# A change to a kernel

A Trainium2 kernel in raw Bass. Each change is traced through the code before it is run; then its result is given, and at the end why.

## The inputs

From the reference program:

~~~python
D_MODEL = 1024
BATCH = 1
SEQ = 256
DEPTH = 4
CTX_LEN = 256
GRID_W = 64
N_MIXERS = 3
WIDTH = D_MODEL
POOL_WINDOWS = (2, 4, 8, 16)
N_POOL_GROUPS = 4
POOL_GROUP = WIDTH // N_POOL_GROUPS
HEAD_DIM = 64
N_HEADS = WIDTH // HEAD_DIM
WIN_ROWS_MAX = 8
WIN_COLS = 16
CONV_WIDTH = 3
EPS = 1e-6
N_POOL_LAYERS = (DEPTH + 2) // 3
N_NA_LAYERS = (DEPTH + 1) // 3
N_CONV_LAYERS = DEPTH // 3
DEPTH_2 = 2
CHUNK = 64
D_HEAD = 64
QBLOCK = 128
ROPE_THETA = 10000.0
A_HEADS = 4
A_DV = 2 * D_HEAD
B_HEADS = 8
B_LOOKBACK = 8
B_BAND = (B_LOOKBACK + 1) * CHUNK
B_MAX_REL = 256
B_REL_SIZE = CHUNK + B_MAX_REL
C_HEADS = 4
C_DV = 2 * D_HEAD
N_BRANCH = 3
D_FF = 2816
A_QK = A_HEADS * 2 * D_HEAD
A_V = A_HEADS * A_DV
B_QKV = B_HEADS * D_HEAD
C_QK = C_HEADS * D_HEAD
C_V = C_HEADS * C_DV
SPLITS = (A_QK, A_QK, A_V, B_QKV, B_QKV, B_QKV, C_QK, C_QK, C_V, C_V, N_BRANCH * D_MODEL)
IN_COLS = sum(SPLITS)
_drawn_inputs = setup_inputs
def setup_inputs(seed=0):
    out = dict(first_inputs(seed))
    for name, value in second_inputs(seed + 1).items():
        if name != "x":
            out[name + "_2"] = value
    return out
def setup_inputs(seed=0):
    import zlib
    import numpy as np
    out = dict(_drawn_inputs(seed))
    spreads = {}
    factors = {'norm_g': 2.746,
     'na_rpb': 8.0,
     'conv_db': 8.0,
     'ffn1_norm_2': 3.905,
     'a_q_norm_2': 7.157,
     'a_k_norm_2': 6.998,
     'a_lambda_k1_2': 3.426,
     'a_subln_2': 13.165,
     'b_q_norm_2': 8.0,
     'b_k_norm_2': 8.0,
     'c_out_norm_2': 6.845,
     'ffn2_norm_2': 3.981,
     'b_rel_bias_2': 3.465}
    for name, (base, spread) in spreads.items():
        noise = np.random.default_rng([zlib.crc32(name.encode()), seed]).standard_normal(out[name].shape)
        drawn = base * np.exp(spread * noise) if base else spread * noise
        out[name] = __import__('jax').numpy.asarray(drawn.astype(out[name].dtype))
    for name, factor in factors.items():
        out[name] = (out[name] * factor).astype(out[name].dtype)
    return out
~~~

## The kernel

This version passes the check below. Parts that the changes do not touch are left out, as marked.

~~~python
from contextlib import ExitStack
import concourse.bass as bass
from concourse import mybir
F32 = mybir.dt.float32
F32R = mybir.dt.float32r
ALU = mybir.AluOpType
ACT = mybir.ActivationFunctionType
AX = mybir.AxisListType
P = 128
D = 1024
SEQ = 256
NT = SEQ // P
KC = D // P
EPS = 1e-6
DEPTH = 4
HD = 64
# ... lines 17 to 23 left out
IN_COLS = 7680
# ... lines 25 to 27 left out
LAM_INIT = (0.8 - 0.6, 0.8 - 0.6 * 0.7408182206817179)
SLOTS = 8
SLOT = 1024
# ... lines 31 to 37 stand in the diff
ADA_SUMMED = (4, 6, 8) + tuple(range(10, DEPTH * ADA_COLS))
def ada_sent(stage, g):
    places = ADA_AT.get(stage, {})
    return [a for at, a in places.items()
            if min(at + (4 if any(at - 6 < p < at for p in places) else 2), GN[stage] - 1) == g]
C_COND, C_FFN1, C_MIX, C_FFN2, C_PSCALE, C_DW, C_DB, C_ADAB, C_NORMG = 0, 16, 32, 48, 64, 80, 104, 112, 208
NCOL = 240
AQ, AK, AV, BQ, BK, BV, CQ, CK, CV, CG, GATES = 0, 512, 1024, 1536, 2048, 2560, 3072, 3328, 3584, 4096, 4608
NA_COLS, NA_CTX, CTX_RES = 4096, 8192, 12288
POOL_TOKENS, POOL_GATE = 2048, 4096
# ... lines 48 to 83 left out
def conditions(a):
    return 2 if a < ADA_COLS + 4 else 1
def ada_of(stage, n):
    return {g - 4 * n: a for g, a in ADA_AT.get(stage, {}).items() if g // 4 == n}
class Signal:
    def __init__(self, sem, name, marks):
        self.sem, self.name, self.n, self.marks = sem, name, 0, marks
    def one(self, what):
        self.n += 1
        self.marks[self.name, what] = self.n
        return 1
    def count(self, what):
        return self.marks.get((self.name, what), 1)
def on(base, step, i):
    return base if i is None else i * step + base
def free(ap, dims, at=0):
    return bass.AP(ap.tensor, ap.offset + at, [list(ap.ap[0])] + [list(d) for d in dims])
def program(nc, I, out, marks):
    na_rows = nc.dram_tensor("na_rows", (GRID_W, NA_ROW), F32, kind="Internal").ap()
    rel_rows = nc.dram_tensor("rel_rows", (LAYERS, P, REL_PITCH), F32, kind="Internal").ap()
    with ExitStack() as ctx:
        def sb(name, shape, dt=F32):
            return ctx.enter_context(nc.sbuf_tensor(name, shape, dt))
        def sem(name):
            return ctx.enter_context(nc.semaphore(name))
# ... lines 109 to 113 left out
        x_res = sb("x_res", [P, NT, D])
        proj = sb("proj", [P, NT * IN_COLS])
        bias = sb("bias", [P, 3072])
        pt = sb("pt", [P, 2048])
        ident = sb("ident", [P, P])
        diag_mask = sb("diag_mask", [P, 2 * P])
        na_mask = sb("na_mask", [P, SEQ])
        cols = sb("cols", [P, NCOL])
        mods = sb("mods", [P, DEPTH * 24, 2])
        gains = sb("gains", [P, DEPTH, 2, KC])
        cond = sb("cond", [P, KC, 32])
# ... lines 125 to 136 left out
        proj_r = nc.alloc_sbuf_tensor_at("proj_r", [P, NT * IN_COLS], F32R, offset=nc.lookup_mloc(proj).addr)
        ps = ctx.enter_context(nc.psum_tensor("ps", [P, 8, 512], F32))
        raw_in = [sem(f"raw_in{s}") for s in range(SLOTS)]
        ada_in = [[sem(f"ada_in{u}{k}") for k in range(4)] for u in range(2)]
        ada_used, ada_turned, ada_read = sem("ada_used"), sem("ada_turned"), sem("ada_read")
        ada_part, ada_totalled = sem("ada_part"), sem("ada_totalled")
        hi_done = sem("hi_done")
# ... lines 144 to 150 stand in the diff
        table_in = sem("table_in")
        final_gain_in = sem("final_gain_in")
        decay_in = sem("decay_in")
        out_done = sem("out_done")
        pe_done, act_done, dve_done = sem("pe_done"), sem("act_done"), sem("dve_done")
        pe_s, act_s, dve_s, part_s = (Signal(x, n, marks) for x, n in ((pe_done, "pe"), (act_done, "act"), (dve_done, "dve"), (ada_part, "part")))
        def reads(b, i=None):
            return on(b // 2 + 2, 1, i)
# ... lines 159 to 165 stand in the diff
            return (pt[:, 0:1024], pt[:, 1024:2048], bias[:, 2048:3072], free(proj[:, 0:1], [[1, 1024]], 14336))[k]
        def ada_sum(a, c, dims, at=0):
            return free(full[:, 0:1], dims, (c if conditions(a) > 1 else a % 2) * 512 + at)
# ... lines 169 to 192 left out
        def na_rows_of(u, dims, at=0):
# ... lines 194 to 245 left out
        def head_rope(m, half=None):
            at, n = ((0, HD) if half is None else (NT * HD + half * 32, 32))
            return free(qt[:, 0:1, 0:1], [[HD, NT], [0, 8], [1, n]], 20 * SEQ + m * 256 + at)
        def plain_rope(half=None):
# ... lines 250 to 262 left out
        def _(sp):
            sent = [0]
            def send(src, dst_shape, i=None):
                g = sent[0]
                slot, prev = g % SLOTS, g - SLOTS
                if prev >= 0:
                    sp.wait_ge(group_used, on(prev + 1, 8, i))
                dst = free(raw[:, slot, 0:1], dst_shape)
# ... lines 271 to 284 stand in the diff
                                  [[NA_ROW - 1, GRID_W], [RPB_C, 4], [1, GRID_W]])
                    sp.dma_start(free(bias[64 * rq:64 * rq + 64, 0:1], [[64, 4], [1, GRID_W]],
                                      (hp % 2) * 1024 + h * 512 + t * 256), src).then_inc(bias_in[hp % 2], 16)
            def narrow(w, blocks, nw, stage=None, prev=None, order=None):
                v = w.rearrange("(c p) n -> p c n", p=P)
                def groups(n0, n, i=None):
                    for j in range(n * 4):
                        b = on(n0 + j // 4, 2, i)
                        c = (j % 4) * 2
                        send(v[:, c:c + 2, bass.ds(b * nw, nw)], [[nw, 2], [1, nw]], i)
                if stage:
# ... lines 296 to 305 stand in the diff
                                x_made(sp, prev, 1, nb)
                            if prev == "p0_out":
                                sp.wait_ge(scratch_in, 16)
                                load_bias(0)
                                load_bias(1)
                        for a in ada_sent(stage, g):
                            ada_weights(a)
# ... lines 313 to 331 left out
            def send_table(dst, src):
                sp.dma_start(dst, src).then_inc(table_in, 16)
            def tables_of(l, part):
# ... lines 335 to 340 left out
                if part == 1:
# ... lines 342 to 344 left out
                    if l == 0:
                        sp.wait_ge(rel_in, 16 * 2 * LAYERS)
# ... lines 347 to 353 left out
            def keep_rel(l):
                for o, n in ((0, REL_ROW), (REL_ROW, REL_PITCH - REL_ROW)):
                    sp.dma_start(rel_rows[l, :, o:o + n], bass.AP(I["rel"].tensor, l * REL_ROW, [[0, P], [1, n]])).then_inc(rel_in, 16)
            def pool_weights(j, stage, prev=None):
                narrow(I["pool_w_in"][j], 4, 512, stage, prev, POOL_ORDER)
                grp = I["pool_w_grp"][j].rearrange("g (c p) n -> p g c n", p=P)
# ... lines 360 to 369 stand in the diff
                if j < 6:
                    sp.wait_ge(dve_done, dve_s.count(("na_l", 2 * j + 1)))
                    load_bias(j + 2)
                send(I["na_w_out"][0][j * P:(j + 1) * P, :], [[1, D]])
                if j in (1, 3):
                    keep_rel(j // 2)
            narrow(I["conv_w_in"][0], 8, 512, "cv_in", "na_out", CV_ORDER)
# ... lines 377 to 402 left out
            for t in range(NT):
                for nb in range(2):
                    half = slice(nb * 512, (nb + 1) * 512)
                    x_made(sp, last_sum, t, nb)
                    sp.dma_start(tile_rows[:, t, half], x_res[:, t, half]).then_inc(out_done, 16)
            sp.wait_ge(out_done, 64)
        @block.gpsimd
        def _(pool):
# ... lines 411 to 414 left out
                                   ALU.subtract).then_inc(lo_done, 1)
            def masked(hp):
# ... lines 417 to 423 stand in the diff
                    pool.wait_ge(const_in, 64)
                    masked(0)
# ... lines 426 to 436 left out
        def _(act):
            parts = [0]
            def split(n, i=None):
                for _ in range(n):
                    s = parts[0]
                    g = s
                    if g >= GROUPS:
                        return
                    act.wait_ge(raw_in[g % SLOTS], on(16 * (g // SLOTS + 1), 16, i))
                    act.activation(w_hi[:, g % SLOTS, :], raw[:, g % SLOTS, :],
                                   ACT.Copy).then_inc(hi_done, 1)
# ... lines 448 to 467 stand in the diff
                               scale=1.0 / D).then_inc(act_done, act_s.one(("rms", key, t)))
            def stream(t):
                return x_res[:, t, :] if t < NT else free(proj[:, 0:1], [[1, D]], CTX_RES + (t - NT) * D)
            def rms_halves(key, prev, t, ahead=0):
# ... lines 472 to 479 left out
                act.activation(rstat[:, t:t + 1], stat[:, 2 * t + 1:2 * t + 2], ACT.Sqrt, bias=stat[:, 8 + t:9 + t],
                               scale=1.0 / D).then_inc(act_done, act_s.one(("rms", key, t)))
            def rows_normed(key, t):
                act.wait_ge(dve_done, dve_s.count(("rinv", key, t)))
                act.activation(pj(t * D, D, D, t=0), stream(t), ACT.Copy, scale=rstat[:, t:t + 1]).then_inc(act_done, act_s.one(("xn", key, t)))
# ... lines 485 to 487 left out
            def gained(key, t, u, l):
                n = KC // units_of(t)
                act.wait_ge(pe_done, pe_s.count(("tp", key, t, u)))
                for f in range(u * n, (u + 1) * n):
                    v = ps[:, turn_bank(key, t, u), (f % n) * P:(f % n + 1) * P]
                    last = act.activation(v, v, ACT.Identity, scale=gains[:, l, t // 2, f:f + 1],
                                          bias=mods[:, 24 * l + f, t // 2:t // 2 + 1])
                last.then_inc(act_done, act_s.one(("full", key, t, u)))
            def high_of_tile(key, t, prev=None, half=None, some=None, by_act=()):
                n = KC // units_of(t)
                for u in some or (range(units_of(t)) if half is None else units_of_half(t, half)):
                    if u in by_act:
                        act.wait_ge(act_done, act_s.count(("full", key, t, u)))
                    else:
                        act.wait_ge(dve_done, dve_s.count(("full", key, t, u)))
                    tile_free(prev, t)
                    act.activation(xt_hi[t // 2][:, u * n:(u + 1) * n, (t % 2) * P:(t % 2 + 1) * P],
                                   ps[:, turn_bank(key, t, u), 0:n * P].rearrange("p (c n) -> p c n", c=n),
                                   ACT.Copy).then_inc(act_done, act_s.one(("xhi", key, t, u)))
# ... lines 507 to 514 left out
            def after_gated(key, prev, tiles, k):
# ... lines 516 to 521 left out
                act.wait_ge(dve_done, dve_s.count(("gains", l, 1 if l < 2 else 0)))
# ... lines 523 to 528 left out
                if tiles > NT:
                    split(1)
                    act.wait_ge(dve_done, dve_s.count(("gains", 1, 1)))
# ... lines 532 to 762 left out
            def mix(l):
# ... lines 764 to 800 left out
                def y_square(i):
                    act.wait_ge(pe_done, pe_s.count(("ao", l, i)))
                    act.activation(free(proj[:, 0:1], [[P, 2], [IN_COLS, 2], [1, P]], BV + (i - 8) * 256),
                                   ps[:, 7, :].rearrange("p (h t n) -> p h t n", h=2, t=2),
                                   ACT.Square).then_inc(act_done, act_s.one(("yc_sq", l, i)))
# ... lines 806 to 818 left out
                for G in range(60):
# ... lines 820 to 846 left out
                    if G == 33:
                        probabilities(MIX_SOFT - 1)
                        act.activation(pj(AV, 512, IN_COLS), pj(AQ, 512, IN_COLS),
                                       ACT.Square).then_inc(act_done, act_s.one(("ya_sq", l)))
# ... lines 851 to 864 left out
                for k in range(4):
                    act.wait_ge(pe_done, pe_s.count(("tp", f"m{l}", 0, k)))
                    act.wait_ge(group_used, end_of(stage) + 1)
                    act.activation(xt_hi[0][:, 2 * k:2 * k + 2, :], ps[:, MERGED_BANK[k], :].rearrange("p (c n) -> p c n", c=2),
                                   ACT.Copy).then_inc(act_done, act_s.one(("xhi", f"m{l}", 0, k)))
# ... lines 870 to 877 stand in the diff
                for t in range(NT):
                    high_of_tile("p0", t, some=(u,))
            act.wait_ge(ctx_in, 16)
            for t in range(NT, 2 * NT):
# ... lines 882 to 892 stand in the diff
            load(rope[:], I["rope"], const_in)
            pool_layer("p0", 0, 2)
# ... lines 895 to 910 left out
            def both_roots(t):
                act.wait_ge(act_done, act_s.count(("fin_xg", t, 1)))
                act.wait_ge(dve_done, dve_s.count(("fin_b", t)))
                act.activation(rstat[:, t:t + 1], stat[:, 5 + 2 * t:6 + 2 * t], ACT.Sqrt, bias=stat[:, 12 + t:13 + t],
                               scale=1.0 / D).then_inc(act_done, act_s.one(("rms", "f10", t)))
                act.activation(rstat[:, 2 + t:3 + t], stat[:, 8 + t:9 + t], ACT.Sqrt, scale=1.0 / D).then_inc(act_done, act_s.one(("fin_r", t)))
# ... lines 917 to 945 left out
        def _(pe):
            held, turned = {}, set()
            def read_out(bank):
                if bank in held:
                    reader, what = held.pop(bank)
                    pe.wait_ge(reader.sem, reader.count(what))
# ... lines 952 to 957 left out
            def bank_of(b, t):
                return 2 * (b % 2) + t % 2 + 4 * (t // 2)
# ... lines 960 to 962 left out
            def ada_products(a, bank):
                for k in range(4):
                    pe.wait_ge(ada_in[ada_place(a)][k], ada_loads(a))
                    for c in range(2):
                        m = 2 * k + c
                        for j in range(4):
                            last = pe.matmul(ps[32 * j:32 * j + 32, bank, 0:P], cond[:, m, :],
                                             free(ada_slot(k, a), [[P, 4], [1, 32]], c * 512 + 32 * j), start=m == 0, stop=m == KC - 1)
                    last.then_inc(ada_used, 1)
# ... lines 972 to 986 left out
            def turn_units(key, t, some):
                n = KC // units_of(t)
                for u in some:
                    bank = turn_bank(key, t, u)
                    read_out(bank)
                    for c in range(n):
                        last = pe.transpose(ps[:, bank, c * P:(c + 1) * P], pj(t * D + (n * u + c) * P, P, D, t=0), ident[:])
                    last.then_inc(pe_done, pe_s.one(("tp", key, t, u)))
                    held[bank] = (dve_s, ("xt", key, t, u))
# ... lines 996 to 1022 left out
            def one_block(b, g, nw, tiles, i=None, ada={}, after=None, ctx_key=None, between=None):
                pe.wait_ge(acc_free[(b - 2) % 2], reads(b - 2, i))
                for k in range(4):
# ... lines 1026 to 1028 left out
                    for t in tiles:
                        if after is not None and k == (0 if len(tiles) > NT else 1) and t == tiles[-2]:
                            pe.wait_ge(ada_read, after + 1)
# ... lines 1032 to 1059 left out
            def feature_block(stage, n, streams, between={}):
                b, g, ada, before = B0[stage] + n, G0[stage] + 4 * n, ada_of(stage, n), max(ada_of(stage, n - 1).values(), default=None)
                pe.wait_ge(acc_free[b % 2], reads(b - 2))
                for k in range(4):
# ... lines 1064 to 1066 left out
                    for j in range(4):
                        if before is not None and (k, j) == ((0, 2) if streams > 1 else (1, 0)):
                            pe.wait_ge(ada_read, before + 1)
# ... lines 1070 to 1079 left out
            def turn_half(t, half):
                pe.wait_ge(dve_done, dve_s.count(("xn", "p0", t)))
                turn_units("p0", t, units_of_half(t, half))
            def start():
                def part(t, k):
                    s = weights(k) if t == 0 else k
                    if t < 2 or k % 2 == 0:
                        pe.wait_ge(dve_done, dve_s.count(("xt", "p0", t, k if t < 2 else k // 2)))
                    for c in range(2):
                        last = mm3(ps[:, bank_of(0, t), :], t, 2 * k + c, w_hi[:, s, c * 512:(c + 1) * 512],
# ... lines 1090 to 1122 stand in the diff
                g, b = G0[stage], B0[stage]
                ada = [ada_of(stage, j) for j in range(n)]
                after = [max(ada[j].values(), default=None) for j in range(n)]
                if stage == "p0_in":
# ... lines 1127 to 1186 left out
            def pool_layer(name, l, streams):
# ... lines 1188 to 1204 left out
                def first_pooled():
                    pe.wait_ge(acc_free[bi % 2], reads(bi + 2))
                    if streams > 1:
                        pe.wait_ge(const_in, 64)
                    else:
                        pe.wait_ge(table_in, 16)
                        pe.wait_ge(ada_read, DEPTH * ADA_COLS)
# ... lines 1212 to 1307 left out
            def na_layer():
# ... lines 1309 to 1315 left out
                def part(n, k, t, bank):
                    s = (g + 4 * n + k) % SLOTS
                    for c in range(2):
                        last = mm3(ps[:, bank, :], t, 2 * k + c, w_hi[:, s, c * 512:(c + 1) * 512],
                                   w_lo[:, s, c * 512:(c + 1) * 512], k == 0 and c == 0, k == 3 and c == 1)
                    if t == 1:
                        last.then_inc(group_used, 1)
# ... lines 1323 to 1420 left out
            def ffn(name, l):
# ... lines 1422 to 1434 left out
                def part(j, k, nb):
                    s = (g + 2 * j + k) % SLOTS
                    for t in range(NT):
                        last = mm3(ps[:, bank_of(b + nb, t), :], t, 2 * (j % 4) + k, w_hi[:, s, nb * 512:(nb + 1) * 512],
                                   w_lo[:, s, nb * 512:(nb + 1) * 512], j + k == 0, False, hidden_buffer(j))
                    if nb == 1:
                        last.then_inc(group_used, 1)
# ... lines 1442 to 1459 left out
            def mix(l):
# ... lines 1461 to 1588 left out
                for k in range(4):
# ... lines 1590 to 1592 left out
                    for t in range(NT):
                        for nb in range(2):
                            last = mm3(ps[:, bank_of(bo + nb, t), :], t, k, w_hi[:, s, nb * 512:(nb + 1) * 512],
                                       w_lo[:, s, nb * 512:(nb + 1) * 512], k == 0, False)
                    last.then_inc(group_used, 1)
                    if k == 1:
# ... lines 1599 to 1608 stand in the diff
            conv_layer()
            pool_layer("p3", 3, 1)
            for l in range(LAYERS):
                ffn("f1", l)
                mix(l)
                ffn("f2", l)
        @block.vector
        def _(dve):
            dve.memset(eps[:], EPS).then_inc(acc_free[0], 1)
            dve.memset(cond[:], 0.0)
            dve.memset(pick[:, 0:1], 0.0)
            dve.memset(pick[:, 1:2], 1.0)
            dve.memset(pick[:, 2:33], 0.0)
# ... lines 1622 to 1632 stand in the diff
                    dve.wait_ge(ada_used, 4 * a + 4)
                if a > 1:
# ... lines 1635 to 1642 stand in the diff
                dve.wait_ge(ada_used, 4 * a)
                for c in range(n):
                    for m in range(KC):
                        k, half = m // 2, m % 2
                        w, scale = ada_slot(k, a)[:, half * 512:(half + 1) * 512], cond[:, m, c:c + 1]
                        if half == 0 and c == 0:
                            dve.wait_ge(ada_in[ada_place(a)][k], ada_loads(a))
# ... lines 1650 to 1657 left out
                        else:
                            to = acc if m < KC - 1 else ada_sum(a, c, [[1, 512]])
# ... lines 1660 to 1666 left out
            def ada_sums(stage, n, tiles, between=None):
                b, some = B0[stage] + n, list(ada_of(stage, n).values())
# ... lines 1669 to 1679 left out
            def squares_turned(to, rows, some=range(4)):
                for i in some:
                    for q in range(4):
                        last = dve.transpose(to(q, 32 * i), rows(i, 32 * q))
                return last
            def layer_gains(l):
                dve.wait_ge(ada_read, ADA_COLS * l + 4)
                for c in range(2 if l < 2 else 1):
                    dve.scalar_tensor_tensor(
# ... lines 1689 to 1702 stand in the diff
                dve.wait_ge(act_done, act_s.count(("rms", key, t)))
                dve.reciprocal(rstat[:, t:t + 1], rstat[:, t:t + 1]).then_inc(dve_done, dve_s.one(("rinv", key, t)))
            def normed(key, t):
                root_inverted(key, t)
                dve.wait_ge(dve_done, dve_s.count(("rinv", key, t)))
                dve.tensor_scalar(pj(t * D, D, D, t=0), stream(t), rstat[:, t:t + 1], None,
                                  ALU.mult).then_inc(dve_done, dve_s.one(("xn", key, t)))
            def sum_of_squares(key, t):
                dve.wait_ge(act_done, act_s.count(("ss", key, t, 0)))
                dve.tensor_scalar(stat[:, 8 + t:9 + t], stat[:, 2 * t:2 * t + 1], 1.0 / D, EPS, ALU.mult,
                                  ALU.add).then_inc(dve_done, dve_s.one(("ssb", key, t)))
            def scaled_tile(key, t, scale, shift, half=None):
                n = KC // units_of(t)
                some = range(units_of(t)) if half is None else units_of_half(t, half)
                for u in some:
                    dve.wait_ge(pe_done, pe_s.count(("tp", key, t, u)))
                    for f in range(u * n, (u + 1) * n):
                        v = ps[:, turn_bank(key, t, u), (f % n) * P:(f % n + 1) * P]
                        last = dve.tensor_scalar(v, v, scale(t // 2, f), shift(t // 2, f), ALU.mult, ALU.add)
                    last.then_inc(dve_done, dve_s.one(("full", key, t, u)))
                    if u != some[0]:
                        low_of_tile(key, t, u - 1, n)
                low_of_tile(key, t, some[-1], n)
            def full_units(key, t, units, scale, shift):
                n = KC // units_of(t)
                for u in units:
                    dve.wait_ge(pe_done, pe_s.count(("tp", key, t, u)))
                    for f in range(u * n, (u + 1) * n):
                        v = ps[:, turn_bank(key, t, u), (f % n) * P:(f % n + 1) * P]
                        last = dve.tensor_scalar(v, v, scale(t // 2, f), shift(t // 2, f), ALU.mult, ALU.add)
                    last.then_inc(dve_done, dve_s.one(("full", key, t, u)))
            def low_of_tile(key, t, u, n):
                dve.wait_ge(act_done, act_s.count(("xhi", key, t, u)))
                at = (slice(None), slice(u * n, (u + 1) * n), slice((t % 2) * P, (t % 2 + 1) * P))
                dve.tensor_tensor(xt_lo[t // 2][at], ps[:, turn_bank(key, t, u), 0:n * P].rearrange("p (c n) -> p c n", c=n),
                                  xt_hi[t // 2][at].bitcast(F32), ALU.subtract).then_inc(dve_done, dve_s.one(("xt", key, t, u)))
# ... lines 1739 to 1747 left out
            def modulated(l):
                return (lambda s, f: gains[:, l, s, f:f + 1]), (lambda s, f: mods[:, 24 * l + f, s:s + 1])
# ... lines 1750 to 1757 left out
            def bank_of(b, t):
                return 2 * (b % 2) + t % 2 + 4 * (t // 2)
# ... lines 1760 to 1816 left out
            def pool_layer(name, l, j, streams):
# ... lines 1818 to 1872 left out
                for n in range(3):
# ... lines 1874 to 1878 left out
                    for s in range(streams):
                        to = free(proj[:, 0:1], [[1, 1024]], (0 if n else POOL_TOKENS) + s * 1024)
# ... lines 1881 to 2078 left out
            def ffn(name, l):
# ... lines 2080 to 2090 left out
                def turned(k):
# ... lines 2092 to 2096 left out
                    for i in range(4):
                        for q in range(4):
                            rows = free(proj[32 * i:32 * i + 32, 0:1], [[P, n], [FF, NT], [1, 32]], 4 * k * P + 32 * q)
                            to = free(ps[32 * q:32 * q + 32, 4 + 2 * (k % 2), 0:1], [[SEQ, n], [P, NT], [1, 32]], 32 * i)
# ... lines 2101 to 2123 left out
            def mix_tables(l, j):
# ... lines 2125 to 2140 left out
                if j >= 6:
                    for m in range(2):
                        at, src, n = ((0, 0, HD), (NT * HD, 32, 32), (NT * HD + 32, 0, 32))[j - 6]
# ... lines 2144 to 2147 left out
            def mix(l):
# ... lines 2149 to 2290 left out
                def y_squares(what, col, c):
                    dve.tensor_reduce(free(stat[:, 0:1], [[4, NT], [1, 4]], c), free(proj[:, 0:1], [[IN_COLS, NT], [P, 4], [1, P]], col),
                                      AX.X, ALU.add).then_inc(dve_done, dve_s.one((what, l)))
# ... lines 2294 to 2303 left out
                for G in range(MIX_FIRST, MIX_FIRST + 2 * MIX_UNITS + 4):
# ... lines 2305 to 2319 left out
                    if G == 17:
# ... lines 2321 to 2323 left out
                        dve.tensor_scalar(lam[:, 5:6], lam[:, 4:5], -LAM_INIT[l], None, ALU.add).then_inc(dve_done, dve_s.one(("neg_lam", l)))
# ... lines 2325 to 2356 left out
                for j in range(6):
# ... lines 2358 to 2362 left out
                    if br:
                        dve.wait_ge(acc_free[(bb + j) % 2], reads(bb + j))
                        m = pj(GATES + nb * 512, 512, IN_COLS)
                        dve.tensor_tensor(m, m, v, ALU.add).then_inc(dve_done, dve_s.one(("merged", l, nb) if br == 2 else ("msum", l, nb)))
                    if j == 3:
                        merged_low(0)
                        merged_low(1)
                merged_low(2)
# ... lines 2371 to 2395 stand in the diff
            na_layer()
            layer_gains(2)
            after_gated("cv", "na_out", "na", 2, modulated(2))
            conv_layer()
            layer_gains(3)
            after_gated("p3", "cv_out", "cv", 2, modulated(3))
# ... lines 2402 to 2407 left out
            def both_sums(t):
# ... lines 2409 to 2412 left out
                dve.tensor_scalar(stat[:, 8 + t:9 + t], stat[:, 2 * t:2 * t + 1], D * EPS, stat[:, 2 * t + 1:2 * t + 2], ALU.add,
                                  ALU.add).then_inc(dve_done, dve_s.one(("fin_a", t)))
                dve.wait_ge(dve_done, dve_s.count(("fin_a", t)))
                dve.tensor_scalar(stat[:, 12 + t:13 + t], stat[:, 8 + t:9 + t], EPS / D, stat[:, 10 + t:11 + t], ALU.mult,
                                  ALU.add).then_inc(dve_done, dve_s.one(("fin_b", t)))
# ... lines 2418 to 2440 left out
            for l in range(LAYERS):
                if l:
                    after_half(f"f1{l}", f"f2_down{l - 1}", 0.5, C_FFN1 + 8 * l)
                ffn("f1", l)
                after_half(f"mix{l}", f"f1_down{l}", 0.5, C_MIX + 8 * l)
                mix(l)
                after_half(f"f2{l}", f"mix_out{l}", 1.0, C_FFN2 + 8 * l)
                ffn("f2", l)
# ... lines 2449 to 2455 stand in the diff
        "a_lambda_q2_2", "a_lambda_k2_2", "a_subln_2", "b_q_norm_2", "b_k_norm_2", "c_out_norm_2", "w_branch_a_2",
        "w_branch_b_2", "w_branch_c_2", "w_out_2", "ffn2_norm_2", "ffn2_w_gate_2", "ffn2_w_up_2", "ffn2_w_down_2")
# ... lines 2458 to 2497 left out
~~~

## The check

Each version is built for the chip and then run in the instruction-level simulator with its race detector on. The run must end, and the outputs must be finite and agree with the reference within bounds. A version can fail by a data race, a semaphore race, a deadlock, NaN or inf, wrong values, a read of memory that it has not written, or a refusal by the build. The simulator fills memory that was never written with NaN and refuses most reads of bytes that still belong to an earlier tile.

## Change 1, to the kernel above

~~~diff
--- before.py
+++ after.py
@@ -31,7 +31,6 @@
 ADA_COLS = 6
 ADA_FIRST = 4
 ADA_PAIRED = 10
-ADA_ORDER = (0, 2, 1, 3) + tuple(range(4, DEPTH * ADA_COLS))
 ADA_AT = {"p0_in": {5: 4, 7: 5, 9: 6, 11: 7, 13: 8, 15: 9},
           "na_in": {5: 10, 7: 11, 9: 12, 11: 13, 13: 14, 15: 15, 17: 16, 19: 17},
           "cv_in": {5: 18, 9: 19, 13: 20, 26: 21}, "p3_in": {5: 22, 11: 23}}
@@ -144,7 +143,8 @@
         lo_done = sem("lo_done")
         group_used = sem("group_used")
         acc_free = [sem("acc_free0"), sem("acc_free1")]
-        param_in, x_in, ctx_in, const_in = sem("param_in"), sem("x_in"), sem("ctx_in"), sem("const_in")
+        cond_in, param_in, ctx_in, const_in = sem("cond_in"), sem("param_in"), sem("ctx_in"), sem("const_in")
+        x_in = [sem("x_in0"), sem("x_in1")]
         bias_in = [sem("bias_in0"), sem("bias_in1")]
         scratch_in, rel_in = sem("scratch_in"), sem("rel_in")
         bias_masked = sem("bias_masked")
@@ -159,7 +159,8 @@
         def ada_place(a):
             return a % 2 if a < ADA_PAIRED else 0
         def ada_loads(a):
-            return 16 * (a // 2 + 1 if a < ADA_PAIRED else ADA_PAIRED // 2 + a - ADA_PAIRED + 1)
+            blocks_in = a // 2 + 1 if a < ADA_PAIRED else ADA_PAIRED // 2 + a - ADA_PAIRED + 1
+            return 16 * (blocks_in + min(blocks_in, ADA_FIRST // 2))
         def ada_slot(k, a):
             if ada_place(a):
                 return proj[:, 8192 + k * 1024:8192 + (k + 1) * 1024]
@@ -271,14 +272,18 @@
                 sp.dma_start(dst, src).then_inc(raw_in[slot], 16)
                 sent[0] += 1
             def ada_weights(a, some=range(4)):
-                v = I["ada_w"][ADA_ORDER[a] // ADA_COLS].rearrange("(c p) n -> p c n", p=P)
+                v = I["ada_w"][a // ADA_COLS].rearrange("(c p) n -> p c n", p=P)
                 for k in some:
                     before = a - 2 if a <= ADA_PAIRED else a - 1
                     if before >= 0:
                         sp.wait_ge(ada_used, 4 * before + k + 1)
-                    n0 = (ADA_ORDER[a] % ADA_COLS) * 512
-                    sp.dma_start(free(ada_slot(k, a), [[512, 2], [1, 512]]), v[:, 2 * k:2 * k + 2, n0:n0 + 512])\
-                      .then_inc(ada_in[ada_place(a)][k], 16)
+                    n0 = (a % ADA_COLS) * 512
+                    if a < ADA_FIRST:
+                        for part in range(2):
+                            n0 = part * D + 256 * a
+                            sp.dma_start(free(ada_slot(k, a), [[512, 2], [1, 256]], 256 * part), v[:, 2 * k:2 * k + 2, n0:n0 + 256])                              .then_inc(ada_in[ada_place(a)][k], 16)
+                        continue
+                    sp.dma_start(free(ada_slot(k, a), [[512, 2], [1, 512]]), v[:, 2 * k:2 * k + 2, n0:n0 + 512])                      .then_inc(ada_in[ada_place(a)][k], 16)
             def load_bias(hp):
                 for h, t, rq in ((h, t, rq) for h in range(2) for t in range(NT) for rq in range(2)):
                     src = bass.AP(na_rows.tensor, (2 * hp + h) * RPB_HEAD + (7 - 2 * t - rq) * RPB_C + 15,
@@ -296,10 +301,14 @@
                     for g in range(4 * blocks):
                         b, c = order[g // 4] if order else g // 4, (g % 4) * 2
                         send(v[:, c:c + 2, b * nw:(b + 1) * nw], [[nw, 2], [1, nw]])
+                        if stage == "p0_in" and g == 0:
+                            ada_weights(0, (2, 3))
+                            ada_weights(1)
                         if stage == "p0_in" and g == 1:
                             sp.dma_start(free(proj[:, 0:1], [[D, NT], [1, D]], CTX_RES),
                                          I["ctx"].rearrange("a (t p) d -> p (a t) d", p=P)).then_inc(ctx_in, 16)
                             ada_weights(2)
+                        if stage == "p0_in" and g == 2:
                             ada_weights(3)
                         if g == 7 and prev:
                             for nb in range(2):
@@ -360,10 +369,7 @@
                 for h in range(2):
                     send(grp[:, 2 * h:2 * h + 2], [[512, 2], [256, 2], [1, 256]])
                 wide(I["pool_w_out"][j], 8)
-            ada_weights(0)
-            ada_weights(1, (0, 1))
-            sp.wait_ge(param_in, 16 * PARAMS)
-            ada_weights(1, (2, 3))
+            ada_weights(0, (0, 1))
             pool_weights(0, "p0_in")
             narrow(I["na_w_in"][0], 8, 512, "na_in", "p0_out", NA_ORDER)
             for j in range(8):
@@ -417,7 +423,6 @@
                 pool.wait_ge(bias_in[hp % 2], 128 * (hp // 2 + 1))
                 both = free(bias[:, 0:1], [[SEQ, 4], [1, SEQ]], (hp % 2) * 1024)
                 pool.tensor_tensor(both, both, free(na_mask[:, 0:1], [[0, 4], [1, SEQ]]), ALU.add).then_inc(bias_masked, 1)
-            pool.wait_ge(dve_done, dve_s.count(("first_gains", 0, 1)))
             first = G0["na_in"] + 24
             for g in range(G0["f1_in0"]):
                 if g == first:
@@ -448,20 +453,22 @@
                     parts[0] += 1
             def load(dst, src, s):
                 act.dma_start(dst, src).then_inc(s, 16)
-            load(ident[:], I["ident"], param_in)
-            for name, r, n in (("c", 0, 8), ("c_ctx", 8, 8), ("ffn1_norm_2", C_FFN1, 16), ("mix_norm_2", C_MIX, 16),
-                               ("ffn2_norm_2", C_FFN2, 16), ("pool_scale", C_PSCALE, 16), ("conv_dw", C_DW, 24),
-                               ("conv_db", C_DB, 8)):
-                load(proj[r:r + n, 0:P], bass.AP(I[name].tensor, 0, [[P, n], [1, P]]), param_in)
-            load(proj[0:96, P:2 * P], bass.AP(I["ada_b"].tensor, 0, [[P, 96], [1, P]]), param_in)
-            load(proj[96:128, P:2 * P], bass.AP(I["norm_g"].tensor, 0, [[P, 32], [1, P]]), param_in)
-            load(x_res[:], I["x"].rearrange("a (t p) d -> p (a t) d", p=P), x_in)
-            act.wait_ge(dve_done, dve_s.count("cols"))
-            act.activation(free(cond[:, 0:1, 0:1], [[1, 2], [32, KC]]), free(cols[:, 0:1], [[8, 2], [1, 8]], C_COND), ACT.Silu).then_inc(act_done, act_s.one("cond"))
+            load(ident[:], I["ident"], cond_in)
+            for name, r in (("c", 0), ("c_ctx", 8)):
+                load(bias[r:r + 8, 0:P], bass.AP(I[name].tensor, 0, [[P, 8], [1, P]]), cond_in)
+            load(bias[0:96, P:2 * P], bass.AP(I["ada_b"].tensor, 0, [[P, 96], [1, P]]), param_in)
+            load(bias[96:128, P:2 * P], bass.AP(I["norm_g"].tensor, 0, [[P, 32], [1, P]]), param_in)
+            for t in range(NT):
+                load(x_res[:, t, :], I["x"].rearrange("a (t p) d -> p (a t) d", p=P)[:, t, :], x_in[t])
+            for name, r, n in (("ffn1_norm_2", C_FFN1, 16), ("mix_norm_2", C_MIX, 16), ("ffn2_norm_2", C_FFN2, 16),
+                               ("pool_scale", C_PSCALE, 16), ("conv_dw", C_DW, 24), ("conv_db", C_DB, 8)):
+                load(bias[r:r + n, 0:P], bass.AP(I[name].tensor, 0, [[P, n], [1, P]]), param_in)
+            act.wait_ge(pe_done, pe_s.count("cond"))
+            act.activation(free(cond[:, 0:1, 0:1], [[1, 2], [32, KC]]), free(ps[:, 4, 0:1], [[8, 2], [1, 8]]), ACT.Silu).then_inc(act_done, act_s.one("cond"))
             def load_sqrt(k):
                 act.activation(warm[:, k:k + 1], eps[:], ACT.Sqrt)
             def rms(key, t, src):
-                act.activation(free(proj[:, 0:1], [[1, D]], t * D), src, ACT.Square,
+                act.activation(free(proj[:, 0:1], [[1, D]], POOL_GATE + t * D), src, ACT.Square,
                                accum_out=stat[:, t:t + 1]).then_inc(act_done, act_s.one(("ss", key, t)))
                 act.wait_ge(act_done, act_s.count(("ss", key, t)))
                 act.activation(rstat[:, t:t + 1], stat[:, t:t + 1], ACT.Sqrt, bias=eps[:],
@@ -870,8 +877,8 @@
                     if k == 1:
                         split(5)
                 split(2)
-            act.wait_ge(x_in, 16)
             for t in range(NT):
+                act.wait_ge(x_in[t], 16)
                 rms("p0", t, stream(t))
             for u in range(2):
                 split(1)
@@ -882,11 +889,13 @@
                 rms("p0", t, stream(t))
             for t in range(NT, 2 * NT):
                 high_of_tile("p0", t, half=0)
-            split(2)
-            for t in range(2 * NT):
+            for u in range(2, 4):
+                split(1)
+                for t in range(NT):
+                    high_of_tile("p0", t, some=(u,))
+            for t in range(NT, 2 * NT):
+                split(1)
                 high_of_tile("p0", t, half=1)
-                if t in (1, 2):
-                    split(1)
             load(free(bias[:, 0:1], [[1, 2048]]), I["bands"], const_in)
             load(diag_mask[:], I["diag_mask"], const_in)
             load(na_mask[:], I["na_mask"], const_in)
@@ -1090,33 +1099,43 @@
                                    w_lo[:, s, c * 512:(c + 1) * 512], k == 0 and c == 0, k == 3 and c == 1)
                     if t == 2 * NT - 1:
                         last.then_inc(group_used, 1)
-                ada_products(0, 0)
-                ada_products(1, 1)
-                turn_half(0, 0)
-                turn_half(1, 0)
-                pe.wait_ge(ada_read, 2)
+                def turn_unit(t, u):
+                    pe.wait_ge(dve_done, dve_s.count(("xn", "p0", t)))
+                    turn_units("p0", t, (u,))
+                ada_products(0, 2)
+                for u in range(2):
+                    for t in range(NT):
+                        turn_unit(t, u)
                 part(0, 0)
+                ada_products(1, 3)
                 part(1, 0)
                 part(0, 1)
-                ada_products(2, 2)
+                part(1, 1)
                 turn_half(2, 0)
                 turn_half(3, 0)
-                part(1, 1)
+                pe.wait_ge(ada_read, 1)
+                ada_products(2, 2)
+                for t in (2, 3):
+                    read_out(bank_of(0, t))
+                    part(t, 0)
+                    part(t, 1)
+                turn_unit(0, 2)
+                pe.wait_ge(ada_read, 2)
                 ada_products(3, 3)
-                read_out(bank_of(0, 2))
-                part(2, 0)
-                part(2, 1)
-                read_out(bank_of(0, 3))
-                part(3, 0)
-                turn_half(0, 1)
-                part(3, 1)
+                pe.wait_ge(ada_read, 3)
+                turn_unit(1, 2)
+                part(0, 2)
+                part(1, 2)
+                turn_unit(0, 3)
                 pe.wait_ge(ada_read, ADA_FIRST)
-                turn_half(1, 1)
-                for t in range(2 * NT):
+                turn_unit(1, 3)
+                turn_half(2, 1)
+                part(0, 3)
+                turn_half(3, 1)
+                part(1, 3)
+                for t in (2, 3):
                     part(t, 2)
                     part(t, 3)
-                    if t < NT:
-                        turn_half(t + 2, 1)
                 read_out(2)
                 read_out(3)
             def blocks(stage, n, nw, key, tiles=(0, 1)):
@@ -1599,10 +1618,13 @@
                         turn_merged(2)
                         turn_merged(3)
                 last_chunks(f"mix_out{l}", f"m{l}", 4, 8, (0, 1), lambda k: k, f"f2{l}")
+            pe.wait_ge(cond_in, 48)
+            pe.transpose(ps[:, 4, 0:16], bias[0:16, 0:P], ident[0:16, 0:16]).then_inc(pe_done, pe_s.one("cond"))
+            held[4] = (act_s, "cond")
             pe.wait_ge(param_in, 16 * PARAMS)
-            pe.transpose(ps[:, 4, 0:112], proj[0:112, 0:P], ident[0:112, 0:112])
-            pe.transpose(ps[:, 4, 112:240], proj[:, P:2 * P], ident[:]).then_inc(pe_done, pe_s.one("cols"))
-            held[4] = (dve_s, "cols")
+            pe.transpose(ps[:, 5, 0:112], bias[0:112, 0:P], ident[0:112, 0:112])
+            pe.transpose(ps[:, 5, 112:240], bias[:, P:2 * P], ident[:]).then_inc(pe_done, pe_s.one("cols"))
+            held[5] = (dve_s, "cols")
             pe.wait_ge(act_done, act_s.count("cond"))
             pool_layer("p0", 0, 2)
             na_layer()
@@ -1622,11 +1644,11 @@
             dve.memset(stat[:], 0.0).then_inc(acc_free[1], 1)
             dve.wait_ge(param_in, 16 * PARAMS)
             dve.wait_ge(pe_done, pe_s.count("cols"))
-            dve.tensor_copy(cols[:], ps[:, 4, 0:NCOL]).then_inc(dve_done, dve_s.one("cols"))
+            dve.tensor_copy(cols[:], ps[:, 5, 0:NCOL]).then_inc(dve_done, dve_s.one("cols"))
             dve.wait_ge(dve_done, dve_s.count("cols"))
             dve.wait_ge(act_done, act_s.count("cond"))
             def ada_block(a, bank):
-                n, to = conditions(a), 4 * ADA_ORDER[a]
+                n = conditions(a)
                 if a in ADA_SUMMED:
                     dve.wait_ge(ada_totalled, ADA_SUMMED.index(a) + 1)
                 else:
@@ -1635,8 +1657,10 @@
                     dve.wait_ge(ada_read, a - 1)
                 dve.transpose(ps[:, bank, P:2 * P], ps[:, bank, 0:P]).then_inc(ada_turned, 1)
                 dve.wait_ge(ada_turned, a + 1)
-                dve.tensor_tensor(mods[:, to:to + 4, 0:n], free(ps[:, bank, 0:1], [[32, 4], [1, n]], P),
-                                  free(cols[:, 0:1], [[1, 4], [0, n]], C_ADAB + to), ALU.add).then_inc(ada_read, 1)
+                for at, to, some in ((0, 2 * a, 2), (2, 8 + 2 * a, 2)) if a < ADA_FIRST else ((0, 4 * a, 4),):
+                    last = dve.tensor_tensor(mods[:, to:to + some, 0:n], free(ps[:, bank, 0:1], [[32, some], [1, n]], P + 32 * at),
+                                             free(cols[:, 0:1], [[1, some], [0, n]], C_ADAB + to), ALU.add)
+                last.then_inc(ada_read, 1)
             def ada_summed(a, bank, between=None):
                 acc, n = ps[:, bank, :], conditions(a)
                 dve.wait_ge(ada_read, a - 1)
@@ -1689,14 +1713,13 @@
                         out=gains[:, l, c, :], in0=mods[:, 24 * l + 8:24 * l + 16, c], scalar=1.0,
                         in1=cols[:, C_NORMG + 8 * l:C_NORMG + 8 * l + 8], op0=ALU.add, op1=ALU.mult).then_inc(dve_done, dve_s.one(("gains", l, c)))
                 dve.wait_ge(dve_done, dve_s.count(("gains", l, 1 if l < 2 else 0)))
-            def first_gains(half):
-                dve.wait_ge(ada_read, 2 * half + 2)
-                at = 4 * half
-                for c in range(2):
-                    dve.scalar_tensor_tensor(
-                        out=gains[:, 0, c, at:at + 4], in0=mods[:, 8 + at:12 + at, c], scalar=1.0, in1=cols[:, C_NORMG + at:C_NORMG + at + 4],
-                        op0=ALU.add, op1=ALU.mult).then_inc(dve_done, dve_s.one(("first_gains", half, c)))
-                dve.wait_ge(dve_done, dve_s.count(("first_gains", half, 1)))
+            def first_gains(q):
+                dve.wait_ge(ada_read, q + 1)
+                dve.scalar_tensor_tensor(out=free(gains[:, 0:1, 0:1, 0:1], [[KC, 2], [1, 2]], 2 * q),
+                                         in0=free(mods[:, 0:1, 0:1], [[1, 2], [2, 2]], 2 * (8 + 2 * q)), scalar=1.0,
+                                         in1=free(cols[:, 0:1], [[0, 2], [1, 2]], C_NORMG + 2 * q),
+                                         op0=ALU.add, op1=ALU.mult).then_inc(dve_done, dve_s.one(("first_gains", q)))
+                dve.wait_ge(dve_done, dve_s.count(("first_gains", q)))
             def stream(t):
                 return x_res[:, t, :] if t < NT else free(proj[:, 0:1], [[1, D]], CTX_RES + (t - NT) * D)
             def root_inverted(key, t):
@@ -2371,25 +2394,25 @@
                 merged_low(3)
             normed("p0", 0)
             normed("p0", 1)
-            ada_block(0, 0)
-            ada_block(1, 1)
-            first_gains(0)
-            for u in range(2):
+            def first_units(q):
+                ada_block(q, 2 + q % 2)
+                first_gains(q)
                 for t in range(NT):
-                    full_units("p0", t, (u,), *modulated(0))
+                    full_units("p0", t, (q,), *modulated(0))
                 for t in range(NT):
-                    low_of_tile("p0", t, u, 2)
+                    low_of_tile("p0", t, q, 2)
+            def ctx_units(half):
+                for t in range(NT, 2 * NT):
+                    full_units("p0", t, (half,), *modulated(0))
+                    low_of_tile("p0", t, half, 4)
+            first_units(0)
+            first_units(1)
             normed("p0", 2)
             normed("p0", 3)
-            ada_block(2, 2)
-            full_units("p0", 2, (0,), *modulated(0))
-            low_of_tile("p0", 2, 0, 4)
-            full_units("p0", 3, (0,), *modulated(0))
-            ada_block(3, 3)
-            low_of_tile("p0", 3, 0, 4)
-            first_gains(1)
-            for t in range(2 * NT):
-                scaled_tile("p0", t, *modulated(0), half=1)
+            ctx_units(0)
+            first_units(2)
+            first_units(3)
+            ctx_units(1)
             pool_layer("p0", 0, 0, 2)
             layer_gains(1)
             after_gated("na", "p0_out", "p0", 4, modulated(1))
@@ -2449,7 +2472,7 @@
             for t in range(NT):
                 for nb in range(2):
                     half_sum(f"f2_down{LAYERS - 1}", t, nb, 0.5)
-PARAMS = 11
+PARAMS = 8
 USED = ("x", "c", "ctx", "c_ctx", "norm_g", "ada_w", "ada_b", "pool_w_in", "pool_w_grp", "pool_scale", "pool_w_out", "na_w_in",
         "na_rpb", "na_w_out", "conv_w_in", "conv_dw", "conv_db", "conv_w_out", "final_g", "ffn1_norm_2", "ffn1_w_gate_2",
         "ffn1_w_up_2", "ffn1_w_down_2", "mix_norm_2", "w_in_2", "a_q_norm_2", "a_k_norm_2", "a_lambda_q1_2", "a_lambda_k1_2",
~~~

### Trace

1. The hunks, in order.
- Constants: `ADA_ORDER` is dropped.
- Semaphores: `cond_in` is added and `x_in` becomes a list of two.
- `ada_loads`: extra counts for blocks 0 to 3.
- `ada_weights`: blocks 0 to 3 arrive as two 256-column DMAs per k.
- `narrow`: ada loads spread over g = 0, 1, 2 of `p0_in`.
- sp main: only `ada_weights(0, (0, 1))` goes first, and the `param_in` wait is gone.
- gpsimd: the `first_gains` wait is gone.
- ACT: parameters land in `bias`, x in two parts; the wait on dve `cols` becomes a wait on pe `cond`; `rms` squares go to `POOL_GATE + t*D`.
- ACT start: splits and `high_of_tile` reordered.
- PE `start()`: reordered, ada banks 2 and 3.
- PE main: a new transpose to bank 4 (`cond`), `cols` moved to bank 5.
- DVE: `cols` copied from bank 5, `ada_block` in two halves, `first_gains` by quarter, reordered start.
- `PARAMS` is 8.

2. Parameter counts. On `cond_in`: ident, c and c_ctx give 3 × 16 = 48, which is `pe.wait_ge(cond_in, 48)`. On `param_in`: ada_b, norm_g and six names give 8 × 16 = 128, matching `PARAMS = 8`. The identity is covered on PE by the earlier `cond_in` wait. Rows 0 to 111 of `bias[:, 0:P]` are filled: 8 + 8 + 16·4 + 24 + 8 = 112. This closes.

3. Ada counts. Place 0 with k fixed receives a = 0 (two DMAs, 32), a = 2 (64), a = 4 (80), 6, 8 (112), 10 (128). `ada_loads` gives 16·(1+1) = 32, 16·(2+2) = 64, 16·(3+2) = 80, and for a = 10 blocks_in 6, 16·8 = 128. Each wait is for everything issued so far. The second fill of a slot is gated by `sp.wait_ge(ada_used, 4 * before + k + 1)`, so it cannot help an earlier wait. This closes.

4. Column mapping. Block a holds shift columns 256a.. and scale columns 1024+256a... The outputs are 128-column groups 2a, 2a+1 and 8+2a, 9+2a. `ada_block` writes exactly `(0, 2*a, 2), (2, 8+2*a, 2)`, reading PSUM at P + 32·at. `first_gains(q)` reads mods at element 2·(8+2q), strides 1 over streams and 2 over features, and writes gains at c·8 + 2q. For q = 3 that is features 14, 15 and gains 6, 7. This is right.

5. Buffers. Squares now occupy proj 4096 to 8191 for t = 0..3; the odd ada slots begin at 8192, ctx is 12288 to 14335, and ada slot 3 is 14336 to 15359. The normalised rows are 0 to 4095. Ada slot 2 is `bias[:, 2048:3072]`, clear of the parameter columns 0 to 255. No overlap is seen.

6. Is there a cycle in the new start order? PE runs products 0, turns units 0 and 1 of both x tiles, then `part(0, 0)`, which needs `first_units(0)`; that needs ada_used 4 and the unit 0 turns, all earlier. PE then runs products 1, so DVE's `first_units(1)` proceeds. `turn_half(2, 0)` needs xn of tile 2, after `first_units(1)`, whose inputs are already issued. Products 2 and `ctx_units(0)` follow. Products 3 wait on ada_read 2, and `turn_unit(1, 2)` on ada_read 3, from `ada_block(2)`, which needs ada_used 12, already issued. `wait_ge(ada_read, ADA_FIRST)` needs `ada_block(3)`, after `first_units(2)`, whose turns precede it. On sp, `ada_weights(2)` waits for block 0's use, and needs only weight groups already sent. ACT's `high_of_tile` order, units 0, 1, context half 0, units 2, 3, context half 1, follows DVE's. No cycle appears.

7. The gpsimd wait: the removed line held it until the first gains. The kept per-group path ends in `lo_done`, but its lines 411 to 414 are left out, so nothing is concluded there.

8. The ACT wait replaced. Formerly `act.wait_ge(dve_done, dve_s.count("cols"))` stood before the Silu. On DVE, `cols` follows `dve.memset(eps[:], EPS)`, `dve.memset(cond[:], 0.0)` and `dve.memset(stat[:], 0.0)`, so that wait also ordered ACT after the three memsets. Now ACT waits for `pe_done` of `cond`. What does PE wait for before it? The lines just above it are `pe.wait_ge(cond_in, 48)`, and `cond_in` is raised only by ACT's own DMAs. The preceding printed PE lines are function bodies.

9. Does some edge still run from DVE to the Silu? The memsets signal only `acc_free[0]` (eps) and `acc_free[1]` (stat), and neither is waited for by ACT or by PE ahead of the `cond` transpose in the printed code. The first `dve_done` increment is `cols`, which PE and ACT do not need for `cond`. The ACT block before the Silu holds only function definitions and `load` calls. So there is no edge.

10. The overlap. The memset writes all [P, 8, 32] of `cond`. The Silu writes `free(cond[:, 0:1, 0:1], [[1, 2], [32, KC]])`, columns 0 and 1 of each of the 8 groups. Both write the same bytes from two engines with nothing between them. The Trainium skill's architecture page says the engines are independent, with their own instruction streams, and that only semaphores order them. DVE's memset is likely earlier in time, since the Silu waits for DMAs, but timing is not an ordering, and the race detector is on.

11. The same loss further on. After the Silu, ACT waits `x_in[t]`, loaded by itself, and runs `rms`, which writes `stat[:, t:t + 1]` as accumulator output and reads `bias=eps[:]`. DVE wrote both by memset. The next waits, `act_done` of `ss`, are ACT's own. So `stat` is a second unordered write pair and `eps` an unordered write and read. The first wait on DVE comes only in `high_of_tile`, after `rms`.

12. PE's reads of `cond` in `ada_products` follow `act_done` of `cond`, which covers the Silu but not the memset of the zero columns 2 to 31. Between them stand waits on param_in and act_done only. That is a further unordered read of DVE's write.

13. Weighing. The counts, mapping and start order hold. The dropped DVE wait leaves `cond`, `stat` and `eps` unordered against ACT, and `cond` against PE, on every schedule. The first met is the `cond` write by the Silu against the memset. Values would probably come out right, so the expected failure is a reported data race. Only an unseen top-level wait in the left-out lines would prevent it.

Verdict before the run: it fails with a data race (chance of passing: 10 in 100).

### Result

The version failed with a data race.

~~~text
RaceCondition: Single-core race (core 0)
WRITE(cond) without proper synchronization with prior op WRITE(cond) which is DVE instruction #2, but this WRITE is only synchronized with DVE instructions through #0.
Prior Instruction I-13553 : DVE Memset out=[dt.float32@cond_set:[[256, 128], [1, 256]]] mode=Const constant=0 
Current Instruction I-2085 : ACT Activation wait:S[pe_done]>=1 out=[dt.float32@cond_set:[[256, 128], [1, 2], [32, 8]]] in=[dt.float32@ps_set+2048:[[4096, 128], [1, 16]], 0, 1, 0] func=ActivationFunctionType.Silu  update:S[act_done]++1
~~~

## Trying a fix

Step 10 found this: the prior write, DVE instruction #2, is the `cond` memset; the current write is the Silu, holding only `pe_done` >= 1 and DVE progress through #0. Waiting for the later `stat` memset's `acc_free[1]` also mends steps 11 and 12.

~~~diff
--- before.py
+++ after.py
@@ -464,4 +464,5 @@
                                ("pool_scale", C_PSCALE, 16), ("conv_dw", C_DW, 24), ("conv_db", C_DB, 8)):
                 load(bias[r:r + n, 0:P], bass.AP(I[name].tensor, 0, [[P, n], [1, P]]), param_in)
+            act.wait_ge(acc_free[1], 1)
             act.wait_ge(pe_done, pe_s.count("cond"))
             act.activation(free(cond[:, 0:1, 0:1], [[1, 2], [32, KC]]), free(ps[:, 4, 0:1], [[8, 2], [1, 8]]), ACT.Silu).then_inc(act_done, act_s.one("cond"))
~~~

The `stat` memset follows the `eps` and `cond` memsets on DVE and raises `acc_free[1]` to 1, so ACT and, through `act_done`, PE come after all three. The memsets wait for nothing, so no cycle arises. Later increments are likely ordered after the first one or after this wait. The main risk is a second fault in the reordered start, whose turn banks and `lo_done` path are left out. Chance of passing: 77 in 100.

The patched version passed the check.

The pass confirms that the `cond` report is gone and that no second fault stopped the check; the patched version was not run on a chip. The wait cures the fault, because it supplies the missing order. The Silu and the x statistics after it can no longer overlap DVE's opening memsets. That later `acc_free[1]` increments are ordered was partly a guess at left-out lines.

## Why change 1 failed

The deciding rule is that engines run independently and are ordered by semaphores alone, from the Trainium skill's architecture page. Before the change, `act.wait_ge(dve_done, dve_s.count("cols"))` protected these lines: the increment it awaited stood after every opening memset in DVE's queue, so one wait for a value also covered the memsets.

The same page calls unsynchronised access to one memory a real hazard, so a chip is exposed. A late memset would zero the Silu's result, though DVE probably runs first; not run.

The trace in hindsight. The verdict before the run was right, and steps 8 to 10 decided it. Recounted, the 48, 128 and 112 of step 2 and the ada loads 32, 64, 80, 112 and 128 of step 3 hold.

Step 11's further fault, on `stat` and `eps`, follows from the printed lines, unless a left-out ACT line before `rms` waits on DVE, but was not reported; the awaited `stat` memset is the last of the opening ones, so the patched version orders it too.

Step 12 says "waits on param_in and act_done only", yet the openings of `pool_layer` and the `p0_in` branch are left out, so it rested on unseen lines. Its "only" also passes over the printed wait for `ada_in` inside `ada_products`, which leads to sp's loads and, for block 0, to no DVE instruction. The repair covers that read through the Silu.

Step 7 stayed open on left-out lines; the patched version also lacks that gpsimd wait, and its pass settles the doubt for the simulator.

To carry over. When a wait is dropped or redirected to another engine, list every earlier write and read that the old wait also covered, directly or through other waits, initial memsets included, and check that a semaphore or a chain of them still orders each before the next access by another engine that conflicts with it.
